# Transformer stack of mixer, attention and feed-forward layers, ordered by a Python scheduler

A Trainium2 kernel in Tile, and a series of changes to it. Each change is traced through the code, then its result is given.

The kernel records every engine call as an `Instr` through `Order.add`, which derives dependencies from the boxes of tiles that each call reads and writes. `arrange` then simulates five engines and picks instructions by key, letting one through only when `fits` finds slots for its new tiles in each tag's `fifo`. `emit` issues the calls in that order inside `manual_schedule`, and a `LazyTile` becomes a real tile when it is first emitted. Activations that enter `mm` are split into high and low F32R parts in tag `op`, weights stream through tags `wr`, `wh` and `wl`, and results accumulate in the PSUM tags `ps` and `pt`. Tile supplies the semaphores and gives each tile its slot at its first write.

## The inputs

The reference program's inputs, by name, type and shape:

~~~text
x: float32 [1, 512, 1024]
p: float32 [1, 1, 512, 256]
mix_norm: float32 [1, 1024]
w_in: float32 [1, 1024, 5120]
w_pool: float32 [1, 4, 256, 256]
pool_scale: float32 [1, 1024]
sgu_norm: float32 [1, 1024]
w_spatial: float32 [1, 8, 128, 128]
b_spatial: float32 [1, 8, 128]
w_branch_a: float32 [1, 1024, 1024]
w_branch_b: float32 [1, 1024, 1024]
w_out: float32 [1, 1024, 1024]
ffn_norm: float32 [1, 1024]
w_up: float32 [1, 1024, 5632]
conv_w: float32 [1, 3, 5632]
conv_b: float32 [1, 5632]
w_down: float32 [1, 2816, 1024]
ple_norm: float32 [1, 1024]
w_ple_gate: float32 [1, 1024, 1024]
w_ple: float32 [1, 256, 1024]
final_norm: float32 [1024]
positions_2: int32 [1, 512]
rel_bias_2: float32 [32, 16]
ffn_norm1_2: float32 [2, 1024]
ffn1_wg_2: float32 [2, 1024, 2816]
ffn1_wu_2: float32 [2, 1024, 2816]
ffn1_wd_2: float32 [2, 2816, 1024]
mix_norm_2: float32 [2, 1024]
ffn_norm2_2: float32 [2, 1024]
ffn2_wg_2: float32 [2, 1024, 2816]
ffn2_wu_2: float32 [2, 1024, 2816]
ffn2_wd_2: float32 [2, 2816, 1024]
a_w_in_2: float32 [1, 1024, 1280]
a_q_gain_2: float32 [1, 64]
a_k_gain_2: float32 [1, 64]
a_sinks_2: float32 [1, 16]
a_w_out_2: float32 [1, 1024, 1024]
b_w_in_2: float32 [1, 1024, 416]
b_q_norm_2: float32 [1, 256]
b_kv_norm_2: float32 [1, 128]
b_w_uq_2: float32 [1, 256, 1536]
b_w_ukv_2: float32 [1, 128, 2048]
b_q_gain_2: float32 [1, 96]
b_k_gain_2: float32 [1, 96]
b_w_out_2: float32 [1, 1024, 1024]
~~~

## The kernel

This version passes the check below. Parts that the changes do not touch are left out, as marked.

~~~python
from contextlib import ExitStack
import fractions
import math
import numpy as np
import concourse.bass as bass
import concourse.tile as tile
from concourse import mybir
F32 = mybir.dt.float32
F32R = mybir.dt.float32r
BF16 = mybir.dt.bfloat16
I32 = mybir.dt.int32
AF = mybir.ActivationFunctionType
ALU = mybir.AluOpType
AX = mybir.AxisListType
PSUM = bass.MemoryType.PSUM
DRAM = bass.MemoryType.DRAM
P = 128
S = 512
D = 1024
KD = D // P
DFF = 2816
KF = DFF // P
EPS = 1e-6
WINDOWS = (2, 4, 8, 16)
NEG = -1e30
CH = 1024
AHEAD = 3
FW = 528
NPS = 4
WINDOW = 3413.0
LAG_A = 2
LAG_B = 2
INV_2PI = 159154943091895335768883763372514362034459645740456448747667344
TURN = []
for _ in range(5):
    _rest = fractions.Fraction(INV_2PI, 10 ** 63) - sum(map(fractions.Fraction, TURN))
    _unit = fractions.Fraction(2) ** (math.floor(math.log2(_rest)) - 10)
    TURN.append(float(_rest // _unit * _unit))
def _blocks(w, ks, c0, c1):
    return [w[k * P:(k + 1) * P, c0:c1] for k in ks]
def _cat(parts):
    return np.concatenate(parts, axis=1)
def pack_mixer(a):
    w = a["w_in"][0]
    out = []
    def proj(c0):
        out.append(_cat(_blocks(w, range(KD), c0, c0 + P)))
    def pool(g):
        wp = a["w_pool"][0][g]
        out.append(_cat([b for m in range(2) for b in _blocks(wp, range(2), m * P, (m + 1) * P)]))
    for g in range(4):
# ... lines 52 to 54 left out
        if g:
            pool(g - 1)
    pool(3)
    for j in range(KD):
        out.append(_cat(_blocks(a["w_branch_a"][0], range(KD), j * P, (j + 1) * P)))
# ... lines 60 to 76 left out
    def pair(j):
        for w in (wa, wb):
            out.append(_cat(_blocks(w, range(KD), j * P, (j + 1) * P)))
    def down(half):
        bl = [b for m in range(KD) for b in _blocks(wd, range(half * 11, half * 11 + 11), m * P, (m + 1) * P)]
        for i in range(0, len(bl), 8):
            out.append(_cat(bl[i:i + 8]))
# ... lines 84 to 90 left out
def pack_conv(a):
    w = a["w_up"][0]
    return pack_up_down(w[:, :DFF], w[:, DFF:], a["w_down"][0])
def pack_ple(a):
    out = []
    for j in range(KD):
        out.append(_cat(_blocks(a["w_ple"][0], range(2), j * P, (j + 1) * P)))
        out.append(_cat(_blocks(a["w_ple_gate"][0], range(KD), j * P, (j + 1) * P)))
    return out
def pack_ffn(which, i):
    def f(a):
        return pack_up_down(a[f"ffn{which}_wg_2"][i], a[f"ffn{which}_wu_2"][i], a[f"ffn{which}_wd_2"][i])
    return f
def pack_out(w):
    return [_cat(_blocks(w, range(4 * half, 4 * half + 4), j * P, (j + 1) * P)) for half in range(2) for j in range(KD)]
# ... lines 106 to 126 left out
def _cols(v):
    return np.ascontiguousarray(v.reshape(-1, P).T)
def _rows(v):
    return np.broadcast_to(v.reshape(1, -1), (P, v.size))
# ... lines 131 to 164 left out
def pack_consts():
# ... lines 166 to 170 left out
    parts = {
# ... lines 172 to 175 left out
        "th": np.tile(th, 4).reshape(P, 1),
# ... lines 177 to 204 left out
class View:
    def __init__(self, base, shape, dtype, steps):
        self.base, self.shape, self.dtype, self.steps = base, shape, dtype, steps
    def _then(self, shape, name, *args, dtype=None, **kw):
        return View(self.base, list(shape), dtype or self.dtype, self.steps + [(name, args, kw)])
    def __getitem__(self, idx):
        ix = idx if isinstance(idx, tuple) else (idx,)
        shape = []
        for i, n in enumerate(self.shape):
            if i >= len(ix):
                shape.append(n)
            elif isinstance(ix[i], slice):
                shape.append(len(range(*ix[i].indices(n))))
        return self._then(shape, "__getitem__", idx)
    def bitcast(self, dt):
        return self._then(self.shape, "bitcast", dt, dtype=dt)
    def unsqueeze(self, d):
        return self._then(self.shape[:d] + [1] + self.shape[d:], "unsqueeze", d)
    def to_broadcast(self, shape):
        return self._then(shape, "to_broadcast", list(shape))
    def rearrange(self, pattern, **sizes):
        left, right = pattern.split("->")
        def terms(side):
            out, cur = [], None
            for w in side.replace("(", " ( ").replace(")", " ) ").split():
                if w == "(":
                    cur = []
                elif w == ")":
                    out.append(cur)
                    cur = None
                elif cur is None:
                    out.append([w])
                else:
                    cur.append(w)
            return out
        size = dict(sizes)
        for group, n in zip(terms(left), self.shape):
            known = math.prod(size.get(w, 1) for w in group)
            for w in group:
                size.setdefault(w, n // known)
        shape = [math.prod(size[w] for w in group) for group in terms(right)]
        return self._then(shape, "rearrange", pattern, **sizes)
    def box(self):
        out = [(0, n) for n in self.base.shape]
        if self.base.pool.pool_psum:
            return out
        for name, args, _ in self.steps:
            if name != "__getitem__":
                break
            ix = args[0] if isinstance(args[0], tuple) else (args[0],)
            for i, s in enumerate(ix):
                r = range(*out[i])[s]
                out[i] = (r.start, r.stop) if isinstance(s, slice) else (r, r + 1)
            if not all(isinstance(s, slice) for s in ix):
                break
        return out
    def real(self):
        r = self.base.real()
        for name, args, kw in self.steps:
            r = getattr(r, name)(*args, **kw)
        return r
class LazyTile(View):
    def __init__(self, pool, shape, dtype, name, tag, bufs):
        View.__init__(self, self, list(shape), dtype, [])
        self.pool, self.name, self.bufs = pool, name, bufs
        self.slot = (id(pool), tag)
        self.tile = None
        self.uses = []
        self.left = 0
    def real(self):
        if self.tile is None:
            self.tile = self.pool.pool.tile(self.shape, self.dtype, name=self.name, tag=self.slot[1], bufs=self.bufs)
        return self.tile
class LazyPool:
    def __init__(self, pool, bufs, space):
        self.pool, self.bufs = pool, bufs
        self.pool_psum, self.is_dram = space == PSUM, space == DRAM
    def tile(self, shape, dtype, name, tag=None, bufs=None):
        return LazyTile(self, shape, dtype, name, tag or name, bufs or self.bufs)
class Instr:
    __slots__ = ("eng", "name", "args", "kw", "deps", "outs", "tiles", "cost", "lat", "new", "table", "n", "after",
                 "ready", "bytes", "key", "rows")
class Engine:
    def __init__(self, order, name):
        self.order, self.name = order, name
    def __getattr__(self, method):
        return lambda *a, **k: self.order.add(self.name, method, a, k)
class Order:
    LAT = 150.0
    TABLES = {AF.Gelu: "g", AF.Silu: "s", AF.Sin: "s", AF.Sigmoid: "d", AF.Exp: "e"}
    def __init__(self, nc):
        self.nc = nc
        self.ops = []
        self.bias = 0
        self.trace = None
        for e in ("tensor", "vector", "scalar", "gpsimd", "sync"):
            setattr(self, e, Engine(self, e))
    @staticmethod
    def _size(v):
        return math.prod(v.shape[1:])
    def _cost(self, o):
        kw, a = o.kw, o.args
        if o.name == "dma_start":
            return 60.0
        if o.eng == "tensor":
            if o.name == "transpose":
                return 107.0
            n = math.prod(kw["rhs"].shape[1:])
            dt = kw["rhs"].dtype
            if dt == F32R:
                return max(n / 2.4 + 0.5, 56.0)
            return 4 * (n / 2.4 + 2.5) if dt == F32 else max(n / 2.4 + 2.5, 27.0)
        out = kw["out"] if "out" in kw else a[0]
        src = kw.get("in_", kw.get("in0", out))
        n = max(self._size(out), self._size(src))
        psum = any(isinstance(v, View) and v.base.pool.pool_psum for v in list(kw.values()) + list(a))
        if o.eng == "scalar":
            extra = sum(isinstance(kw.get(k), View) for k in ("scale", "bias", "accum_out"))
            near = isinstance(src, View) and src.base.pool.pool_psum
            return n / 1.2 + (51 if near else 95) + 93 * extra
        if o.eng == "vector":
            if o.name == "memset":
                return 20.0
            if o.name == "reciprocal":
                return 6.3 * n + 70
            fast = o.name in ("tensor_copy", "tensor_scalar") and not psum
            extra = sum(isinstance(kw.get(k), View) for k in ("scalar", "scalar1"))
            return n / (1.92 if fast else 0.96) + 70 + 59 * extra
        if o.name == "memset":
            return 50.0
        return (3.4 if o.name == "tensor_copy" else 2.24) * n + 80
    def add(self, eng, name, args, kw):
        o = Instr()
        o.eng, o.name, o.args, o.kw = eng, name, args, kw
        o.n = len(self.ops)
        o.key = o.n + self.bias
        vals = list(args) + list(kw.values())
        outs = [kw[k] for k in ("out", "accum_out") if isinstance(kw.get(k), View)]
        if "out" not in kw and args and isinstance(args[0], View):
            outs.append(args[0])
        deps, o.new, o.tiles = set(), [], []
        for v in vals:
            if isinstance(v, View) and v.base not in o.tiles:
                o.tiles.append(v.base)
                v.base.left += 1
                if not v.base.uses:
                    o.new.append(v.base)
        for write, vs in ((False, [v for v in vals if isinstance(v, View) and not any(v is w for w in outs)]),
                          (True, outs)):
            for v in vs:
                box, kept = v.box(), []
                for use in v.base.uses:
                    p, pbox, pwrite = use
                    meet = all(a < d and c < b for (a, b), (c, d) in zip(box, pbox))
                    if p is not o and meet and (write or pwrite):
                        deps.add(p)
                    if not (write and p is not o and all(a <= c and d <= b for (a, b), (c, d) in zip(box, pbox))):
                        kept.append(use)
                v.base.uses = kept + [(o, box, write)]
        o.deps = deps
        o.table = self.TABLES.get(kw.get("func")) if eng == "scalar" else None
        o.cost = self._cost(o)
        o.rows = kw["rhs"].shape[0] / P if "rhs" in kw else 1.0
        o.bytes = 0
        if name == "dma_start":
            v = kw["out"] if isinstance(kw["out"], View) else kw["in_"]
            o.bytes = 4 * math.prod(v.shape)
        self.ops.append(o)
        return o
    def arrange(self):
        import heapq
        count, uses = {}, {}
        after = [[] for _ in self.ops]
        for o in self.ops:
            count[o.n] = len(o.deps)
            o.ready = 0.0
            for d in o.deps:
                after[d.n].append(o)
            for b in o.new:
                uses.setdefault(b.slot, []).append((o.key, b))
        fifo = {k: [b for _, b in sorted(v, key=lambda z: z[0])] for k, v in uses.items()}
        head = {k: 0 for k in fifo}
        free = {k: v[0].bufs for k, v in fifo.items()}
        engines = ("tensor", "vector", "scalar", "gpsimd", "sync")
        wait = {e: [] for e in engines}
        able = {e: [] for e in engines}
        clock = {e: 0.0 for e in engines}
        table, dma = None, 0.0
        warm, busy, window = False, 0.0, 0.0
        done = []
        events = []
        for o in self.ops:
            if not count[o.n]:
                heapq.heappush(wait[o.eng], (0.0, o.key, o.n))
        now, out = 0.0, []
        placed = set()
        def fits(o):
            need = {}
            if any(id(b) not in placed and b not in o.new for b in o.tiles):
                return False
            for b in o.new:
                need[b.slot] = need.get(b.slot, 0) + 1
            for k, c in need.items():
                if free[k] < c or any(b not in o.new for b in fifo[k][head[k]:head[k] + c]):
                    return False
            return True
        while len(out) < len(self.ops):
            progress = False
            while events and events[0][0] <= now:
                _, n, kind = heapq.heappop(events)
                progress = True
                for b in self.ops[n].tiles:
                    b.left -= 1
                    if not b.left:
                        free[b.slot] = free.get(b.slot, 0) + 1
            for e in engines:
                if clock[e] > now:
                    continue
                while wait[e] and wait[e][0][0] <= now:
                    _, k, n = heapq.heappop(wait[e])
                    heapq.heappush(able[e], (k, n))
                if not able[e]:
                    continue
                held, pick = [], None
                while able[e] and len(held) < 64:
                    k, n = heapq.heappop(able[e])
                    o = self.ops[n]
                    if fits(o) and (e != "scalar" or o.table is None or o.table == table
                                                   or not any(self.ops[m].table is not None for _, m in held)):
                        if pick is None or (o.table == table and k < pick[0] + 150):
                            if pick is not None:
                                held.append(pick)
                            pick = (k, n)
                            if e != "scalar" or o.table is None or o.table == table:
                                break
                            continue
                    held.append((k, n))
                for h in held:
                    heapq.heappush(able[e], h)
                if pick is None:
                    continue
                o = self.ops[pick[1]]
                for b in o.new:
                    placed.add(id(b))
                    free[b.slot] -= 1
                    head[b.slot] += 1
                c = o.cost
                if e == "tensor":
                    while now >= window + WINDOW:
                        warm = busy > 0.6 * WINDOW
                        busy, window = 0.0, window + WINDOW
                    if not warm:
                        c *= 2
                    busy += c * o.rows
                if o.table is not None and o.table != table:
                    table = o.table
                    c += 1283.0
                clock[e] = now + c
                if self.trace is not None:
                    self.trace[o.n] = (now, now + c)
                end = now + c
# ... lines 466 to 470 left out
                for x in after[o.n]:
                    x.ready = max(x.ready, end + (0.0 if x.eng == o.eng == "tensor" else self.LAT))
                    count[x.n] -= 1
                    if not count[x.n]:
                        heapq.heappush(wait[x.eng], (x.ready, x.key, x.n))
                progress = True
            if len(out) == len(self.ops):
                break
            nxt = [t for t in [events[0][0] if events else None] + [clock[e] for e in engines]
                   + [wait[e][0][0] for e in engines if wait[e]] if t is not None and t > now]
            if not nxt:
                if progress:
                    continue
                stuck = [(e, self.ops[n].name, n, [b.name for b in self.ops[n].new]) for e in engines
                         for _, n in sorted(able[e])[:2]]
                raise RuntimeError(f"no order found: {stuck}")
# ... lines 487 to 489 left out
    def emit(self):
        def real(v):
            return v.real() if isinstance(v, View) else v
        for o in self.arrange():
            getattr(getattr(self.nc, o.eng), o.name)(*[real(a) for a in o.args],
                                                     **{k: real(v) for k, v in o.kw.items()})
class Weights:
    def __init__(self, nc, pool, flat, sizes):
        self.nc, self.pool, self.flat, self.sizes = nc, pool, flat, sizes
        self.off = 0
        self.made = 0
        self.used = 0
        self.ready = {}
    def _make(self):
        nc, i = self.nc, self.made
        n = self.sizes[i]
        raw = self.pool.tile([P, CH], F32, name="wr", tag="wr", bufs=3)[:, :n]
        h = self.pool.tile([P, CH], F32R, name="wh", tag="wh", bufs=AHEAD + 1)[:, :n]
        lo = self.pool.tile([P, CH], F32R, name="wl", tag="wl", bufs=AHEAD + 1)[:, :n]
# ... lines 509 to 520 left out
    def next(self, n):
        while self.made < len(self.sizes) and self.made <= self.used + AHEAD:
            self._make()
        assert self.sizes[self.used] == n, (self.used, self.sizes[self.used], n)
        r = self.ready.pop(self.used)
        self.used += 1
        return r
class Core:
    def __init__(self, ctx, tc, A, sizes, vo, co):
        self.tc, self.A = tc, A
        self.nc = nc = Order(tc.nc)
        def pool(name, bufs, space=None):
            kw = {} if space is None else {"space": space}
            return LazyPool(ctx.enter_context(tc.tile_pool(name=name, bufs=bufs, **kw)), bufs, space)
# ... lines 535 to 543 left out
        self.vec = self.cp.tile([P, A["vec"].shape[1]], F32, name="vec")
        self.con = self.cp.tile([P, A["con"].shape[1]], F32, name="con")
        self.ones = self.cp.tile([P, P], F32, name="ones")
        self.mcol = self.cp.tile([P, 1], F32, name="mcol")
        self.x = [self.xp.tile([P, S], F32, name=f"x{j}") for j in range(KD)]
# ... lines 549 to 560 left out
    def c(self, name, n, o=0):
        i = self.co[name] + o
        return self.con[:, i:i + n]
    def v(self, name, j=0, n=1):
        i = self.vo[name] + j
        return self.vec[:, i:i + n]
    def f(self, n=S):
        return self.fp.tile([P, FW], F32, name="f", tag="f", bufs=12)[:, :n]
    def e(self, n=S, dt=F32):
        return self.fp.tile([P, FW], dt, name="e", tag="e", bufs=6)[:, :n]
    def op(self):
        t = self.opp.tile([P, 2, S], F32R, name="op", tag="op")
        return t[:, 0], t[:, 1]
    def opf(self):
        return self.opp.tile([P, 2 * S], F32, name="opf", tag="op")
    def ps(self):
        return self.pp.tile([P, S], F32, name="ps", tag="ps", bufs=NPS)
    def pt(self):
        return self.pp.tile([P, S], F32, name="pt", tag="pt", bufs=8 - NPS)
    def sm(self, tag, shape, dt=F32, bufs=None):
        return self.smp.tile([P] + shape, dt, name=tag, tag=tag, bufs=bufs)
    def scratch(self):
        t, at = self.opf(), [0]
        def take(n, dt=F32):
            r = t[:, at[0]:at[0] + n]
            at[0] += n
            return r if dt == F32 else r.bitcast(dt)
        return take
    def step(self, n=1):
        for _ in range(n):
            if self.bg:
                self.bg.pop(0)()
    def mm(self, ps, w, x, start, stop):
        te = self.nc.tensor
        te.matmul(ps, lhsT=w[0], rhs=x[0], start=start, stop=False)
        te.matmul(ps, lhsT=w[0], rhs=x[1], start=False, stop=False)
        te.matmul(ps, lhsT=w[1], rhs=x[0], start=False, stop=stop)
    def proj(self, ops, w, o=0, ps=None):
        ps = ps if ps is not None else self.ps()
        for k in range(len(ops)):
            self.mm(ps, self.wsl(w, o + k * P, P), ops[k], k == 0, k == len(ops) - 1)
        return ps
    def wsl(self, w, o, n):
        return w[0][:, o:o + n], w[1][:, o:o + n]
    def split(self, src, dst=None, scale=None):
        nc = self.nc
        h, lo = dst if dst is not None else self.op()
        if scale is None:
            nc.scalar.copy(out=h, in_=src)
            nc.vector.tensor_tensor(out=lo, in0=src, in1=h.bitcast(F32), op=ALU.subtract)
        else:
            nc.scalar.activation(out=h, in_=src, func=AF.Copy, scale=scale)
            nc.vector.scalar_tensor_tensor(out=lo, in0=src, scalar=scale, in1=h.bitcast(F32),
                                           op0=ALU.mult, op1=ALU.subtract)
        return h, lo
# ... lines 616 to 628 left out
    def sumsq(self, srcs):
        nc = self.nc
        acc = None
        for s in srcs:
            q = self.f()
            nc.scalar.activation(out=q, in_=s, func=AF.Square)
            if acc is None:
                acc = q
            else:
                nc.vector.tensor_tensor(out=acc, in0=acc, in1=q, op=ALU.add)
        return acc
    def mean_tok(self, acc, n):
        nc = self.nc
        ps = self.pt()
        for t in range(4):
            nc.tensor.matmul(ps[:, t:t + 1], lhsT=acc[:, t * P:(t + 1) * P], rhs=self.mcol, start=True, stop=True)
        v = self.sm("msv", [4])
        nc.vector.tensor_scalar(out=v, in0=ps[:, 0:4], scalar1=float(D) / n, scalar2=EPS, op0=ALU.mult, op1=ALU.add)
        return v
    def rstd_tok(self, tag="rtok"):
        return self.rsqrt(self.mean_tok(self.sumsq(self.x), D), 4, tag)
    def bcast(self, y):
        nc = self.nc
        dg = self.f()
        for t in range(4):
            nc.vector.tensor_scalar(out=dg[:, t * P:(t + 1) * P], in0=self.c("id", P), scalar1=y[:, t:t + 1],
                                    scalar2=None, op0=ALU.mult)
        ps = self.pt()
        nc.tensor.matmul(ps, lhsT=self.ones, rhs=dg, start=True, stop=True)
        o = self.f()
        nc.scalar.copy(out=o, in_=ps)
        return o
    def operands(self, gain):
        return [self.split(self.x[j], scale=gain[:, j:j + 1]) for j in range(KD)]
    def mul(self, out, a, b):
        self.nc.vector.tensor_tensor(out=out, in0=a, in1=b, op=ALU.mult)
        return out
    def mixer(self):
        nc, W = self.nc, self.W
        xo = self.operands(self.v("mix", 0, KD))
        nc.bias = 40
        rt = self.rstd_tok()
        rB = self.bcast(rt)
        nc.bias = 0
        ws, bs = [], []
        tri = self.c("tri", P)
        for i in range(2):
            ws.append(self.e())
            bs.append(self.e())
            nc.gpsimd.dma_start(out=ws[i], in_=self.A["wsT"][:, i * S:(i + 1) * S])
            nc.gpsimd.dma_start(out=bs[i], in_=self.A["bsp"][:, i * S:(i + 1) * S])
            w4 = ws[i].rearrange("p (h t) -> p h t", h=4)
            nc.gpsimd.tensor_tensor(out=w4, in0=w4, in1=tri.unsqueeze(1).to_broadcast([P, 4, P]), op=ALU.mult)
        def window(g, j):
            w = WINDOWS[g]
            ps = self.proj(xo, W.next(CH))
            z = self.f(FW)
            nc.vector.memset(z[:, 0:16], 0.0)
            self.mul(z[:, 16:], ps, rB)
            cur, sh = z, 1
            while sh < w:
                nx = self.f(FW)
                nc.vector.memset(nx[:, 0:16], 0.0)
                eng = nc.gpsimd if sh in (1, 4) else nc.vector
                eng.tensor_tensor(out=nx[:, 16:], in0=cur[:, 16:], in1=cur[:, 16 - sh:FW - sh], op=ALU.add)
                cur, sh = nx, 2 * sh
            self.mul(cur[:, 16:16 + w - 1], cur[:, 16:16 + w - 1], self.c(f"rc{w}", w - 1))
            o = self.f()
            nc.vector.scalar_tensor_tensor(out=o, in0=cur[:, 16:], scalar=1.0 / w, in1=z[:, 16:],
                                           op0=ALU.mult, op1=ALU.subtract)
            return self.split(o)
        pooled, ya = {}, {}
        def pool(g):
            w = W.next(4 * P)
            for m in range(2):
                ps = self.proj(pooled[g], w, m * 2 * P)
                ya[2 * g + m] = self.split(ps, scale=self.v("psc", 2 * g + m))
        def gate():
            ps = self.proj(xo, W.next(CH))
            s = self.mul(self.f(), ps, rB)
            nc.scalar.activation(out=s, in_=s, func=AF.Sigmoid)
            return s
        tt = []
        for g in range(4):
# ... lines 713 to 716 left out
            if g:
                pool(g - 1)
        pool(3)
        ya = [ya[j] for j in range(KD)]
        for j in range(KD):
            ps = self.proj(ya, W.next(CH))
            self.mul(tt[j], tt[j], ps)
        vo = [self.opf() for _ in range(4)]
        ss = self.sm("vss", [4, 2])
        for half in range(2):
            pss = [self.ps() for _ in range(4)]
# ... lines 728 to 734 left out
            for t in range(4):
                g = vo[t][:, half * S:(half + 1) * S]
                nc.scalar.activation(out=g, in_=pss[t], func=AF.Gelu, scale=rt[:, t:t + 1])
                q = self.f()
                nc.scalar.activation(out=q, in_=g, func=AF.Square, accum_out=ss[:, t, half:half + 1])
        sv = self.sm("vsv", [4])
        nc.vector.tensor_tensor(out=sv, in0=ss[:, :, 0], in1=ss[:, :, 1], op=ALU.add)
# ... lines 742 to 784 left out
    def out_proj(self, ops):
        for m in range(KD):
            ps = self.proj(ops, self.W.next(CH))
            self.nc.vector.tensor_tensor(out=self.x[m], in0=ps, in1=self.x[m], op=ALU.add)
    def half_proj(self, ops, m):
        ps = self.proj(ops, self.W.next(4 * P))
        self.nc.vector.tensor_tensor(out=self.x[m], in0=ps, in1=self.x[m], op=ALU.add)
# ... lines 792 to 833 left out
        def pair(j):
            a = conv(j)
            nc.scalar.activation(out=a, in_=a, func=AF.Gelu)
            b = conv(KF + j)
            self.mul(a, a, b)
            return self.split(a)
# ... lines 840 to 870 left out
    def ffn(self, name):
        xo = self.operands(self.v(name, 0, KD))
        rB = self.bcast(self.rstd_tok())
        self.swiglu(xo, rB)
# ... lines 875 to 885 left out
    def plan_bias(self):
        nc, A = self.nc, self.A
        self.bias = self.dp.tile([16, P, 4, 2 * P], F32, name="bias")
        st = {}
        def setup():
# ... lines 891 to 898 left out
            self.hi = self.cp.tile([P, np_], F32, name="poshi")
            self.lo = self.cp.tile([P, np_], F32, name="poslo")
# ... lines 901 to 907 left out
            for i in range(3):
                b = self.cp.tile([P, 64], BF16, name=f"rbp{i}")
# ... lines 910 to 913 left out
        def chunk(n, sh, c):
# ... lines 915 to 919 left out
            g = self.fp.tile([P, 8, P], BF16, name="g", tag="e", bufs=6)
# ... lines 921 to 943 left out
        def flush():
            for dst, src in st.pop("out", []):
                nc.sync.dma_start(out=dst, in_=src)
        def step(*at):
            flush()
            chunk(*at)
# ... lines 950 to 955 left out
        self.bg.append(flush)
    def transpose(self, ps, src):
        self.nc.tensor.transpose(out=ps, in_=src, identity=self.c("id", P))
    def attn_a(self):
# ... lines 960 to 964 left out
        def tok(pss):
            w = [W.next(CH) for _ in range(2)]
            for t in range(4):
                for k in range(KD):
                    self.mm(pss[t], (xo[k][0][:, t * P:(t + 1) * P], xo[k][1][:, t * P:(t + 1) * P]),
                            self.wsl(w[k // 4], (k % 4) * 256, 256), k == 0, k == KD - 1)
        def norms(fs, tag):
            nh = fs[0].shape[1] // 64
            ss = self.sm("ass" + tag, [2, nh])
            for i, f in enumerate(fs):
                q = self.f(nh * 64)
                nc.gpsimd.tensor_tensor(out=q, in0=f, in1=f, op=ALU.mult)
                nc.vector.tensor_reduce(out=ss[:, i], in_=q.rearrange("p (h d) -> p h d", h=nh), axis=AX.X, op=ALU.add)
            sv = ss.rearrange("p a b -> p (a b)")
            nc.vector.tensor_scalar(out=sv, in0=sv, scalar1=1.0 / 64, scalar2=EPS, op0=ALU.mult, op1=ALU.add)
            y = self.rsqrt(sv, 2 * nh, "ay" + tag)
            for i, f in enumerate(fs):
                f = f.rearrange("p (h d) -> p h d", h=nh)
                self.mul(f, f, y[:, i * nh:(i + 1) * nh].unsqueeze(2).to_broadcast([P, nh, 64]))
        def turned(srcs):
            ps = self.pt()
            for t in range(4):
                self.transpose(ps[:, t * P:(t + 1) * P], srcs[t])
            return ps
        def project():
            banks = [self.ps() for _ in range(2)]
            pss = [banks[t // 2][:, (t % 2) * 256:(t % 2) * 256 + 256] for t in range(4)]
            tok(pss)
            return pss
# ... lines 994 to 1001 left out
        kb = [self.opp.tile([P, 2, S], F32R, name="op", tag="op") for _ in range(2)]
        ps = turned([kf[t // 2][:, (t % 2) * P:(t % 2 + 1) * P] for t in range(4)])
        for g in range(2):
            r, z = slice(64 * g, 64 * g + 64), slice(64 - 64 * g, 128 - 64 * g)
            self.split(ps[r], [k[r, g] for k in kb], scale=self.v("ak")[r])
            for k in kb:
                nc.scalar.activation(out=k[z, g], in_=self.ones[z, 0:1].to_broadcast([64, S]), func=AF.Copy, scale=0.0)
        fs = []
        def quarter():
            pss = project()
            f = [self.f() for _ in range(2)]
            for t in range(4):
                nc.scalar.activation(out=f[t // 2][:, (t % 2) * 256:(t % 2 + 1) * 256], in_=pss[t], func=AF.Copy,
                                     scale=rt[:, t:t + 1])
            norms(f, "q")
            fs.append(f)
        def queries(j):
            o = (j % 2) * P
            return self.split(turned([fs[j // 2][t // 2][:, (t % 2) * 256 + o:(t % 2) * 256 + o + P] for t in range(4)]),
                              scale=gq)
        def soft(j, q):
            ss = []
            for kv in range(2):
                b = self.opf()
                nc.sync.dma_start(out=b[:, P:], in_=self.bias[kv * 8 + j].rearrange("q n s -> q (n s)")[:, P:])
                ss.append(b.rearrange("p (n s) -> p n s", n=4))
            mx = self.sm("amx", [2, 4], bufs=3)
            for n in range(4):
                lo = P if n == 0 else 0
                ps = self.ps().rearrange("p (k s) -> p k s", k=2)[:, :, lo:]
                kr = slice((n - 1) * P + lo, (n + 1) * P)
                self.mm(ps, [z[:, n * P:(n + 1) * P] for z in q], [k[:, :, kr] for k in kb], True, True)
                for kv in range(2):
                    s = ss[kv][:, n, lo:]
                    nc.vector.tensor_tensor_reduce(out=s, in0=ps[:, kv], in1=s, op0=ALU.add, op1=ALU.max, scale=1.0,
                                                   scalar=NEG, accum_out=mx[:, kv, n:n + 1])
            for kv in range(2):
                s = ss[kv]
                snk = self.v("snk", kv * 8 + j)
                nm = self.sm("anm", [4], bufs=4)
                nc.vector.tensor_scalar(out=nm, in0=mx[:, kv], scalar1=snk, scalar2=-1.0, op0=ALU.max, op1=ALU.mult)
                den = self.sm("aden", [4], bufs=4)
                es = self.sm("aes", [4], bufs=4)
                for n in range(4):
                    lo = P if n == 0 else 0
                    nc.scalar.activation(out=s[:, n, lo:], in_=s[:, n, lo:], func=AF.Exp, bias=nm[:, n:n + 1],
                                         accum_out=den[:, n:n + 1])
                nc.scalar.activation(out=es, in_=nm, func=AF.Exp, bias=snk)
                nc.vector.tensor_tensor(out=den, in0=den, in1=es, op=ALU.add)
                nc.vector.reciprocal(out=den, in_=den)
                nc.gpsimd.tensor_tensor(out=s[:, 0, P:], in0=s[:, 0, P:], in1=den[:, 0:1].to_broadcast([P, P]),
                                        op=ALU.mult)
                nc.gpsimd.tensor_tensor(out=s[:, 1:], in0=s[:, 1:],
                                        in1=den[:, 1:].unsqueeze(2).to_broadcast([P, 3, 256]), op=ALU.mult)
            return ss
        ot = {}
        def pv(j, ss):
            ps = self.ps()
            for kv in range(2):
                s = ss[kv]
                pc, pp = self.pt(), self.pt()
                for n in range(4):
                    self.transpose(pc[:, n * P:(n + 1) * P], s[:, n, P:])
                    if n:
                        self.transpose(pp[:, n * P:(n + 1) * P], s[:, n, :P])
                cur, prv = self.e(), self.e()
                nc.scalar.copy(out=cur, in_=pc)
                nc.vector.tensor_copy(out=prv[:, P:], in_=pp[:, P:])
                c = slice(64 * kv, 64 * kv + 64)
                for n in range(4):
                    r = ps[c, n * P:(n + 1) * P]
                    nc.tensor.matmul(r, lhsT=vt[:, n * P:(n + 1) * P][:, c], rhs=cur[:, n * P:(n + 1) * P],
                                     start=True, stop=(n == 0))
                    if n:
                        nc.tensor.matmul(r, lhsT=vt[:, (n - 1) * P:n * P][:, c], rhs=prv[:, n * P:(n + 1) * P],
                                         start=False, stop=True)
            ot[j] = self.split(ps)
        quarter()
        quarter()
        pend = []
        q = [queries(0)]
        filler = list(range(KD))
        for j in range(8):
            if j < 2:
                quarter()
            if j < 7:
                q.append(queries(j + 1))
            pend.append((j, soft(j, q.pop(0))))
            if len(pend) > LAG_A:
                pv(*pend.pop(0))
            if j > 3 + LAG_A:
                for _ in range(2):
                    self.half_proj([ot[k] for k in range(4)], filler.pop(0))
        for it in pend:
            pv(*it)
            for _ in range(2):
                if filler:
                    self.half_proj([ot[k] for k in range(4)], filler.pop(0))
        while filler:
            self.half_proj([ot[k] for k in range(4)], filler.pop(0))
        for m in range(KD):
            self.half_proj([ot[k] for k in range(4, 8)], m)
    def plan_rope(self):
        nc = self.nc
        N = 64
        def setup():
            sc = self.scratch()
            pi, pf = sc(4, I32), sc(4)
            nc.gpsimd.dma_start(out=pi, in_=self.A["pos"][:, S + P:S + P + 4])
            nc.vector.tensor_copy(out=pf, in_=pi)
            ang = sc(N).rearrange("p (a b) -> p a b", a=4)
# ... lines 1113 to 1123 left out
            pr, ki = sc(N), sc(N, I32)
            def frac(dst, src):
                nc.vector.tensor_copy(out=ki, in_=src)
                nc.vector.tensor_tensor(out=dst, in0=src, in1=ki, op=ALU.subtract)
            for part in reversed(TURN):
                for a in (a2, a1):
                    nc.vector.tensor_scalar(out=pr, in0=a, scalar1=part, scalar2=None, op0=ALU.mult)
                    frac(pr, pr)
                    nc.vector.tensor_tensor(out=acc, in0=acc, in1=pr, op=ALU.add)
            def centre(dst, src, shift):
                nc.vector.tensor_scalar(out=dst, in0=src, scalar1=shift, scalar2=None, op0=ALU.add)
                nc.vector.tensor_scalar(out=pr, in0=dst, scalar1=12582912.0, scalar2=None, op0=ALU.add)
                nc.vector.tensor_scalar(out=pr, in0=pr, scalar1=12582912.0, scalar2=None, op0=ALU.subtract)
# ... lines 1137 to 1147 left out
            for nm in ("bqr", "bkr"):
                tc_ = self.cp.tile([P, 4, 32], F32, name="tc" + nm)
                ts_ = self.cp.tile([P, 4, 32], F32, name="ts" + nm)
# ... lines 1151 to 1158 left out
    def attn_b(self):
# ... lines 1160 to 1162 left out
        mbb = self.cp.tile([P, P], BF16, name="mbb")
        idb = self.cp.tile([P, P], BF16, name="idb")
# ... lines 1165 to 1268 left out
        def turned(srcs):
            ps = self.pt()
            for t in range(4):
                self.transpose(ps[:96, t * P:(t + 1) * P], srcs[t])
            return ps[:96]
        dst = [(0, 0), (1, 0), (2, 0), (1, 3 * P)]
        def heads(st, hd):
# ... lines 1276 to 1280 left out
            return qT, kT
        def soft(qT, kT):
            a, b = self.opf(), self.e()
            e = [a[:, 0:P], a[:, P:3 * P], a[:, 3 * P:6 * P], b]
            pss = [self.ps() for _ in range(3)]
            sc = [pss[w][:, o:o + (n + 1) * P] for n, (w, o) in enumerate(((0, 0), (1, 0), (0, P), (2, 0)))]
            mx = self.sm("bmx", [4], bufs=3)
            den = self.sm("bden", [4], bufs=3)
            nm = self.sm("bnm", [4], bufs=3)
            for n in (3, 2, 0, 1):
                nc.tensor.matmul(sc[n], lhsT=qT[:, n * P:(n + 1) * P], rhs=kT[:, :(n + 1) * P], start=True, stop=False)
                nc.tensor.matmul(sc[n][:, n * P:], lhsT=idb, rhs=mbb, start=False, stop=True)
                nc.vector.tensor_reduce(out=mx[:, n:n + 1], in_=sc[n], axis=AX.X, op=ALU.max)
            nc.vector.tensor_scalar(out=nm, in0=mx, scalar1=-scale, scalar2=None, op0=ALU.mult)
            for n in (3, 2, 0, 1):
                nc.scalar.activation(out=e[n], in_=sc[n], func=AF.Exp, scale=scale, bias=nm[:, n:n + 1],
                                     accum_out=den[:, n:n + 1])
            nc.vector.reciprocal(out=den, in_=den)
            for n in (3, 2, 0, 1):
                if n == 3:
                    nc.vector.tensor_scalar(out=e[n], in0=e[n], scalar1=den[:, n:n + 1], scalar2=None, op0=ALU.mult)
                else:
                    nc.gpsimd.tensor_tensor(out=e[n], in0=e[n], in1=den[:, n:n + 1].to_broadcast([P, (n + 1) * P]),
                                            op=ALU.mult)
            return e
        ot = {}
        acc = {}
        def pv(st, hd, e, pair):
            pss = [self.pt() for _ in range(3)]
            for n in range(4):
                for t in range(n + 1):
                    db, do = dst[t]
                    c = do + (n - t) * P
                    self.transpose(pss[db][:, c:c + P], e[n][:, t * P:(t + 1) * P])
            pt = [self.f() for _ in range(3)]
            nc.scalar.copy(out=pt[0], in_=pss[0])
            nc.vector.tensor_copy(out=pt[1], in_=pss[1])
            nc.scalar.copy(out=pt[2][:, :2 * P], in_=pss[2][:, :2 * P])
            if hd % 2 == 0:
                acc[pair] = self.ps()
            ps = acc[pair][(hd % 2) * 64:(hd % 2) * 64 + 64]
            for t in range(4):
                db, do = dst[t]
                w = (4 - t) * P
                nc.tensor.matmul(ps[:, t * P:], lhsT=st["v"][:, t * 256 + hd * 64:t * 256 + hd * 64 + 64],
                                 rhs=pt[db][:, do:do + w], start=(t == 0), stop=(t == 3))
            if hd % 2:
                ot[pair] = self.split(acc.pop(pair))
# ... lines 1329 to 1355 left out
    def emit(self):
        with self.tc.manual_schedule():
            self.nc.emit()
    def finish(self, y):
        for j in range(KD):
            self.nc.sync.dma_start(out=y[j * P:(j + 1) * P, :], in_=self.x[j])
PHASES = [
# ... lines 1363 to 1396 left out
def kernel(**inputs):
# ... lines 1398 to 1402 left out
    A = {}
    for name, arr in arrays.items():
        A[name] = nc.dram_tensor(f"in_{name}", arr.shape, mybir.dt.from_np(arr.dtype), kind="ExternalInput").ap()
    A["yT"] = nc.dram_tensor("out_y", (D, S), F32, kind="ExternalOutput").ap()
# ... lines 1407 to 1412 left out
~~~

## The check

Each version is built for the chip and then run in the instruction-level simulator with its race detector on. The run must end, and the outputs must be finite and agree with the reference within bounds. A version can fail by a data race (a PSUM bank conflict among them), a semaphore race, a deadlock, NaN or inf, wrong values, a read of memory that it has not written, or a refusal by the build. The simulator fills memory that was never written with NaN and refuses most reads of bytes that still belong to an earlier tile. Tile gives a tile its slot at its first write; tiles of one tag take their slots in the order in which the code first writes them, while other ready work may be reordered; a deadlock over slots is found when the kernel is built.

## Change 1, to the kernel above

~~~diff
--- before.py
+++ after.py
@@ -245,18 +245,20 @@
         shape = [math.prod(size[w] for w in group) for group in terms(right)]
         return self._then(shape, "rearrange", pattern, **sizes)
     def box(self):
-        out = [(0, n) for n in self.base.shape]
-        if self.base.pool.pool_psum:
-            return out
-        for name, args, _ in self.steps:
-            if name != "__getitem__":
-                break
-            ix = args[0] if isinstance(args[0], tuple) else (args[0],)
-            for i, s in enumerate(ix):
-                r = range(*out[i])[s]
-                out[i] = (r.start, r.stop) if isinstance(s, slice) else (r, r + 1)
-            if not all(isinstance(s, slice) for s in ix):
-                break
+        whole = [(0, n) for n in self.base.shape]
+        if self.base.pool.pool_psum or not self.steps or self.steps[0][0] != "__getitem__":
+            return whole
+        ix = self.steps[0][1][0]
+        ix = ix if isinstance(ix, tuple) else (ix,)
+        out = []
+        for i, n in enumerate(self.base.shape):
+            if i >= len(ix):
+                out.append((0, n))
+            elif isinstance(ix[i], slice):
+                r = range(*ix[i].indices(n))
+                out.append((r.start, r.stop))
+            else:
+                out.append((ix[i], ix[i] + 1))
         return out
     def real(self):
         r = self.base.real()
@@ -320,16 +322,14 @@
         psum = any(isinstance(v, View) and v.base.pool.pool_psum for v in list(kw.values()) + list(a))
         if o.eng == "scalar":
             extra = sum(isinstance(kw.get(k), View) for k in ("scale", "bias", "accum_out"))
-            near = isinstance(src, View) and src.base.pool.pool_psum
-            return n / 1.2 + (51 if near else 95) + 93 * extra
+            return n / 1.2 + 95 + 93 * extra
         if o.eng == "vector":
             if o.name == "memset":
                 return 20.0
             if o.name == "reciprocal":
                 return 6.3 * n + 70
             fast = o.name in ("tensor_copy", "tensor_scalar") and not psum
-            extra = sum(isinstance(kw.get(k), View) for k in ("scalar", "scalar1"))
-            return n / (1.92 if fast else 0.96) + 70 + 59 * extra
+            return n / (1.92 if fast else 0.96) + 70
         if o.name == "memset":
             return 50.0
         return (3.4 if o.name == "tensor_copy" else 2.24) * n + 80
@@ -666,10 +666,8 @@
     def mixer(self):
         nc, W = self.nc, self.W
         xo = self.operands(self.v("mix", 0, KD))
-        nc.bias = 40
         rt = self.rstd_tok()
         rB = self.bcast(rt)
-        nc.bias = 0
         ws, bs = [], []
         tri = self.c("tri", P)
         for i in range(2):
~~~

The change makes `box()` use only a view's first `__getitem__` step, simplifies the `scalar` and `vector` terms of `_cost`, and drops the `nc.bias = 40` around `rstd_tok` and `bcast` in `mixer`. Two things are to be checked: whether every use that `add` drops as covered by the new box is already ordered before the covering write, and whether `arrange` still finds an order within each tag's slots.

The `kept` filter drops a use only when the current access is a write and the earlier box lies inside its box. Boxes are not empty, so `meet` is true and `deps.add(p)` has run. A later access that meets the dropped box also meets the larger one, and so depends on that write. Stopping at the first `__getitem__` only enlarges boxes: `z[:, 0:16]` of `self.f(FW)` now claims all 528 columns. Every dropped use stays ordered.

With `self.bias` at 0, `o.key` equals `o.n`, so each `fifo` is in recorded order. Take the lowest-numbered instruction not yet picked. Its dependencies are picked, its older tiles are in `placed`, and its new tiles head their tags. Slots still held belong to earlier tiles with uses left, the set that recorded order itself keeps live. The diff changes no slot need; in the unbiased stretch `sumsq` keeps `acc` and one `q`, and `bcast` keeps `dg` and `o`, out of 12 `f` slots. `_cost` moves only clocks, so `arrange` keeps advancing.

Verdict: it passes the check.

Result: the version passed the check.

## Change 2, on top of change 1

~~~diff
--- before.py
+++ after.py
@@ -429,7 +429,7 @@
                 while able[e] and len(held) < 64:
                     k, n = heapq.heappop(able[e])
                     o = self.ops[n]
-                    if fits(o) and (e != "scalar" or o.table is None or o.table == table
+                    if (not o.new or fits(o)) and (e != "scalar" or o.table is None or o.table == table
                                                    or not any(self.ops[m].table is not None for _, m in held)):
                         if pick is None or (o.table == table and k < pick[0] + 150):
                             if pick is not None:
~~~

The picking loop in `arrange` now calls `fits` only for an instruction that has tiles in `o.new`, so the others skip the `placed` test. Two things are to be checked: whether each write to a disjoint box, such as `e[0]` after `e[2]` in `attn_b`'s `soft`, follows the instruction that places its tile, and whether `free` and `head` match the slots Tile hands out.

In `attn_b`'s `soft`, the Exp for `e[2]` writes columns 3P to 6P of `a` and holds `a` in `o.new`; the one for `e[0]` writes columns 0 to P. The boxes do not meet, so no edge joins them, and `e[0]` can be emitted while `e[2]` waits for a slot.

The same gap in `attn_a` is met first. The first `split` places both `kb` tiles, but the zero fills `out=k[z, g]` touch the other 64 rows and read only `self.ones`. They are ready once `ones` is written, so an idle ScalarE takes them far ahead. Tile then gives both tiles an `op` slot while `free` and `head` stand still: `arrange` counts at least two slots too many.

It therefore emits a `nc.scalar.copy(out=h, in_=src)` that finds every `op` slot taken. `emit` issues the calls inside `manual_schedule`, which fixes ScalarE's order, so everything behind it stops. With the reads of `raw`, which stand in lines left out, among that work, the three `wr` slots stay full. The next weight DMA waits for one, and the matmuls that would release `op` tiles wait for that weight. The circle closes.

Verdict: it deadlocks.

Result: the version deadlocked.

~~~text
DeadlockException: Deadlock detected!
Tile wr_4298 (needed by I-4299, InstDMACopy from kernel.py::494) is waiting for a slot of tag 'wr' (without tag= or offset=, a tile's tag is its name) of pool 'w' (bufs=3); all of that tag's slots are held by wr_4133, wr_4183, wr_4247.
Tile op_4265 (needed by I-4266, InstTensorCopy from kernel.py::494) is waiting for a slot of tag 'op' (without tag= or offset=, a tile's tag is its name) of pool 'op' (bufs=22); all of that tag's slots are held by op_118, op_2528, op_2565, op_2603, op_2641, op_2679, op_2717, op_2755, op_2793, op_2927, op_3059, op_3185, op_3306, op_3434, op_3551, op_3672, op_3789, op_3910, op_4027, op_4148, op_96, opf_484.
If the tiles on a line above must be live at the same time, raise bufs= for their tag or give some of them another tag.
[cut]
~~~

## Change 3, on top of change 1

~~~diff
--- before.py
+++ after.py
@@ -244,22 +244,6 @@
                 size.setdefault(w, n // known)
         shape = [math.prod(size[w] for w in group) for group in terms(right)]
         return self._then(shape, "rearrange", pattern, **sizes)
-    def box(self):
-        whole = [(0, n) for n in self.base.shape]
-        if self.base.pool.pool_psum or not self.steps or self.steps[0][0] != "__getitem__":
-            return whole
-        ix = self.steps[0][1][0]
-        ix = ix if isinstance(ix, tuple) else (ix,)
-        out = []
-        for i, n in enumerate(self.base.shape):
-            if i >= len(ix):
-                out.append((0, n))
-            elif isinstance(ix[i], slice):
-                r = range(*ix[i].indices(n))
-                out.append((r.start, r.stop))
-            else:
-                out.append((ix[i], ix[i] + 1))
-        return out
     def real(self):
         r = self.base.real()
         for name, args, kw in self.steps:
@@ -271,7 +255,7 @@
         self.pool, self.name, self.bufs = pool, name, bufs
         self.slot = (id(pool), tag)
         self.tile = None
-        self.uses = []
+        self.written, self.read = [], []
         self.left = 0
     def real(self):
         if self.tile is None:
@@ -343,24 +327,26 @@
         if "out" not in kw and args and isinstance(args[0], View):
             outs.append(args[0])
         deps, o.new, o.tiles = set(), [], []
+        bases = {}
         for v in vals:
-            if isinstance(v, View) and v.base not in o.tiles:
-                o.tiles.append(v.base)
-                v.base.left += 1
-                if not v.base.uses:
-                    o.new.append(v.base)
-        for write, vs in ((False, [v for v in vals if isinstance(v, View) and not any(v is w for w in outs)]),
-                          (True, outs)):
-            for v in vs:
-                box, kept = v.box(), []
-                for use in v.base.uses:
-                    p, pbox, pwrite = use
-                    meet = all(a < d and c < b for (a, b), (c, d) in zip(box, pbox))
-                    if p is not o and meet and (write or pwrite):
-                        deps.add(p)
-                    if not (write and p is not o and all(a <= c and d <= b for (a, b), (c, d) in zip(box, pbox))):
-                        kept.append(use)
-                v.base.uses = kept + [(o, box, write)]
+            if isinstance(v, View):
+                bases[id(v.base)] = v.base
+        wr = {id(v.base) for v in outs}
+        for i, b in bases.items():
+            o.tiles.append(b)
+            b.left += 1
+            if not b.written and i in wr and not b.read:
+                o.new.append(b)
+            deps.update(b.written)
+            if i in wr:
+                deps.update(b.read)
+                if b.pool.is_dram:
+                    deps.difference_update(b.written)
+                    b.written.append(o)
+                else:
+                    b.written, b.read = [o], []
+            else:
+                b.read.append(o)
         o.deps = deps
         o.table = self.TABLES.get(kw.get("func")) if eng == "scalar" else None
         o.cost = self._cost(o)
@@ -397,11 +383,8 @@
             if not count[o.n]:
                 heapq.heappush(wait[o.eng], (0.0, o.key, o.n))
         now, out = 0.0, []
-        placed = set()
         def fits(o):
             need = {}
-            if any(id(b) not in placed and b not in o.new for b in o.tiles):
-                return False
             for b in o.new:
                 need[b.slot] = need.get(b.slot, 0) + 1
             for k, c in need.items():
@@ -429,7 +412,7 @@
                 while able[e] and len(held) < 64:
                     k, n = heapq.heappop(able[e])
                     o = self.ops[n]
-                    if fits(o) and (e != "scalar" or o.table is None or o.table == table
+                    if (not o.new or fits(o)) and (e != "scalar" or o.table is None or o.table == table
                                                    or not any(self.ops[m].table is not None for _, m in held)):
                         if pick is None or (o.table == table and k < pick[0] + 150):
                             if pick is not None:
@@ -445,7 +428,6 @@
                     continue
                 o = self.ops[pick[1]]
                 for b in o.new:
-                    placed.add(id(b))
                     free[b.slot] -= 1
                     head[b.slot] += 1
                 c = o.cost
@@ -687,8 +669,7 @@
             while sh < w:
                 nx = self.f(FW)
                 nc.vector.memset(nx[:, 0:16], 0.0)
-                eng = nc.gpsimd if sh in (1, 4) else nc.vector
-                eng.tensor_tensor(out=nx[:, 16:], in0=cur[:, 16:], in1=cur[:, 16 - sh:FW - sh], op=ALU.add)
+                nc.gpsimd.tensor_tensor(out=nx[:, 16:], in0=cur[:, 16:], in1=cur[:, 16 - sh:FW - sh], op=ALU.add)
                 cur, sh = nx, 2 * sh
             self.mul(cur[:, 16:16 + w - 1], cur[:, 16:16 + w - 1], self.c(f"rc{w}", w - 1))
             o = self.f()
~~~

The change replaces box tracking with whole-tile `written` and `read` lists, exempts DRAM writes from ordering among themselves, drops `placed`, and runs all the doubling adds of `window` on `gpsimd`. Two things are to be checked: whether every later access to an on-chip tile depends on the instruction holding it in `o.new`, and whether reads of `self.bias` stay ordered after all the DMAs that write them.

The first write of an on-chip tile finds `b.written` and `b.read` empty, enters it in `o.new`, and sets `b.written, b.read = [o], []`. Every later access to an on-chip tile runs `deps.update(b.written)`, and each writer there depended on the one before, so the chain ends at the placing instruction. The zero fills `out=k[z, g]` in `attn_a` thus follow the `split` that places `kb`. `arrange` queues an instruction only when its `count` is zero, so skipping `fits` for an empty `o.new` never touches an unplaced on-chip tile.

A DMA into `self.bias` removes earlier writers from `deps` but executes `b.written.append(o)`, so the list keeps them all. A load in `soft` takes the `else` branch after `deps.update(b.written)` and waits for every one recorded. A later write may be emitted before the placing one, but `bias` is its tag's only tile, so no slot is contested.

The moved adds use `f` tiles in SBUF, which GpSimd can reach, and the whole-tile lists order each after the memset of `nx[:, 0:16]`.

Verdict: it passes the check.

Result: the version passed the check.

## Change 4, on top of change 1

~~~diff
--- before.py
+++ after.py
@@ -397,11 +397,8 @@
             if not count[o.n]:
                 heapq.heappush(wait[o.eng], (0.0, o.key, o.n))
         now, out = 0.0, []
-        placed = set()
         def fits(o):
             need = {}
-            if any(id(b) not in placed and b not in o.new for b in o.tiles):
-                return False
             for b in o.new:
                 need[b.slot] = need.get(b.slot, 0) + 1
             for k, c in need.items():
@@ -429,7 +426,7 @@
                 while able[e] and len(held) < 64:
                     k, n = heapq.heappop(able[e])
                     o = self.ops[n]
-                    if fits(o) and (e != "scalar" or o.table is None or o.table == table
+                    if (not o.new or fits(o)) and (e != "scalar" or o.table is None or o.table == table
                                                    or not any(self.ops[m].table is not None for _, m in held)):
                         if pick is None or (o.table == table and k < pick[0] + 150):
                             if pick is not None:
@@ -445,7 +442,6 @@
                     continue
                 o = self.ops[pick[1]]
                 for b in o.new:
-                    placed.add(id(b))
                     free[b.slot] -= 1
                     head[b.slot] += 1
                 c = o.cost
~~~

The change removes the `placed` set from `arrange` and calls `fits` only for instructions with tiles in `o.new`. Two things are to be checked: whether every instruction with empty `o.new` depends on the one that first writes each of its tiles, and whether one with a new tile, such as the `Square` writing `q` and `ss[:, t, half:half + 1]`, runs only after its other tiles hold slots.

In `attn_a` the first `split` writes `k[r, g]` and holds the two `kb` tiles in `o.new`. The zero fills `out=k[z, g]` have empty `o.new`, cover the other 64 rows and read only `self.ones`. No box meets, so nothing ties them to that `split`; an idle ScalarE runs them as soon as `ones` is written.

The first `Square` holds `q` and `ss` in `o.new`; the later ones hold only `q`. Their `q` tiles share tag `f`, and `fits` admits only the head of that `fifo`, so the first `Square` goes first and `ss` has its slot. This place holds.

The fills do damage. Tile gives both `kb` tiles an `op` slot at that early write, but `free[b.slot] -= 1` waits for the `split`, so `arrange` believes in at least two slots that are taken. It emits a `nc.scalar.copy(out=h, in_=src)` with no `op` slot left. Everything queued behind it on ScalarE stops. With the reads of `raw`, which stand in lines left out, among that work, the three `wr` slots stay held, the next weight DMA waits, and the matmuls that would free `op` tiles lack that weight: a deadlock.

Verdict: it deadlocks.

Result: the version deadlocked.

~~~text
DeadlockException: Deadlock detected!
Tile wr_4298 (needed by I-4299, InstDMACopy from kernel.py::490) is waiting for a slot of tag 'wr' (without tag= or offset=, a tile's tag is its name) of pool 'w' (bufs=3); all of that tag's slots are held by wr_4133, wr_4183, wr_4247.
Tile op_4265 (needed by I-4266, InstTensorCopy from kernel.py::490) is waiting for a slot of tag 'op' (without tag= or offset=, a tile's tag is its name) of pool 'op' (bufs=22); all of that tag's slots are held by op_118, op_2528, op_2565, op_2603, op_2641, op_2679, op_2717, op_2755, op_2793, op_2927, op_3059, op_3185, op_3306, op_3434, op_3551, op_3672, op_3789, op_3910, op_4027, op_4148, op_96, opf_484.
If the tiles on a line above must be live at the same time, raise bufs= for their tag or give some of them another tag.
[cut]
~~~
